# A change to a kernel

A Trainium2 kernel in raw Bass. Each change is traced through the code before it is run; then its result is given, and at the end why.

## The inputs

From the reference program:

~~~python
D_MODEL = 1024
BATCH = 1
SEQ = 1024
DEPTH = 1
DEC_BATCH = 8
DEC_SEQ = 4
PAST_LEN = 256
PAGE_SIZE = 128
HEAD_DIM = 64
W_FOX = D_MODEL // 4
W_NSA = D_MODEL // 4
W_HG = D_MODEL // 2
H_FOX = W_FOX // HEAD_DIM
H_NSA = W_NSA // HEAD_DIM
DK_HG = 128
DV_HG = 128
H_HG = W_HG // DV_HG
N_NSA_BRANCH_KV = 6
P_IN = 3 * W_FOX + H_FOX + W_NSA + N_NSA_BRANCH_KV * HEAD_DIM + 3 * H_NSA + 2 * H_HG * DK_HG + 2 * W_HG
Q_BLOCK = 128
FOX_FGATE_BIAS = 4.0
CMP_LEN = 32
CMP_STRIDE = 16
CMP_HIDDEN = 128
SLC_LEN = 64
SLC_TOPN = 16
N_LOCAL_FORCED = 2
WINDOW = 512
N_BUCKETS = 32
MAX_DIST = 128
HG_CHUNK = 64
N_EXPERTS = 16
N_GROUPS = 4
E_PER_GROUP = N_EXPERTS // N_GROUPS
TOPK = 2
D_EXPERT = 256
ALPHA = (2 * DEPTH) ** 0.25
BETA = (8 * DEPTH) ** -0.25
EPS = 1e-5
NEG = -1e30
BIG = 1e30
TINY = 1e-30
F32 = jnp.float32
kernel_name = 'hybrid_fox_nsa_hgrn2_grouped_moe_step'
~~~

The reference program's inputs, by name, type and shape:

~~~text
x_prompt: float32 [1, 1024, 1024]
x_sample: float32 [8, 4, 1024]
cache_fox_kv: float32 [1, 20, 128, 2, 4, 64]
cache_fox_logf: float32 [1, 20, 128, 4]
cache_nsa_kv: float32 [1, 20, 128, 4, 64]
state_nsa_win: float32 [1, 8, 256, 2, 64]
state_hgrn: float32 [1, 8, 4, 128, 128]
page_table: int32 [8, 2]
ln_in_g: float32 [1024]
ln_in_b: float32 [1024]
w_in: float32 [1, 1024, 3472]
b_in: float32 [1, 3472]
hg_lb_logits: float32 [1, 512]
hg_norm_g: float32 [1, 128]
nsa_cmp_w1: float32 [1, 2, 32, 64, 128]
nsa_cmp_w2: float32 [1, 2, 128, 64]
nsa_cmp_pe: float32 [1, 2, 32, 64]
rel_bias_table: float32 [32, 4]
w_out: float32 [1, 1024, 1024]
ln1_g: float32 [1, 1024]
ln1_b: float32 [1, 1024]
router_w: float32 [1024, 16]
router_bias: float32 [16]
exp_w1: float32 [1, 16, 1024, 256]
exp_w3: float32 [1, 16, 1024, 256]
exp_w2: float32 [1, 16, 256, 1024]
ln2_g: float32 [1, 1024]
ln2_b: float32 [1, 1024]
~~~

## The kernel

This version passes the check below. Parts that the changes do not touch are left out, as marked.

~~~python
import math
from contextlib import ExitStack
import numpy as np
import concourse.bass as bass
from concourse import mybir
F32 = mybir.dt.float32
I32 = mybir.dt.int32
ALU = mybir.AluOpType
ACT = mybir.ActivationFunctionType
AXX = mybir.AxisListType.X
P = 128
D = 1024
NC = D // P
# ... lines 14 to 16 left out
NTOK = SEQ + NS
NT = 9
# ... lines 19 to 22 left out
NE, FE = 16, 256
HR = 64
HALVES = NE + (2 * NTOK - NE) // HR
SEG = HALVES // 4
TILES = HALVES // 2
SLOTS = HALVES * HR
NLIM = -(-NTOK // HR)
assert HALVES == 4 * SEG
ALPHA = 2 ** 0.25
# ... lines 32 to 34 left out
TINY = 1e-30
# ... lines 36 to 55 left out
CONST = {}
def shape_constants():
# ... lines 58 to 73 left out
    q_of, bk = i // 32, i % 32
# ... lines 75 to 95 left out
    put("limits", np.tile(np.where(np.arange(NLIM) > 0, np.arange(NLIM) * float(HR), -1.0), (P, 1)))
    put("iota", np.tile(np.arange(P) * 1.0, (P, 1)))
    tokens = np.arange(NT)[None, :] * P + i[:, None]
    put("token_id", np.tile(np.where(tokens < NTOK, tokens, 0), (1, 2)))
    put("token", (np.arange(NT)[None, :] * P + i[:, None] < NTOK))
    put("logit_sum", (i[:, None] % 32 == np.arange(NE)[None, :]))
# ... lines 102 to 104 left out
    for n, m_ in enumerate(LEVELS):
# ... lines 106 to 118 left out
class Events:
    def __init__(self, nc, ctx, known):
        self.nc, self.ctx, self.known = nc, ctx, known
# ... lines 122 to 133 left out
class Engine:
# ... lines 135 to 138 left out
    def at(self, event):
        key, n = self.ev.known[event] if self.ev.known else ("counting", 1)
        return self.ev.sem(key), n
    def own(self):
        return self.ev.sem(self.last), self.ev.count[self.last]
    def done(self, *events):
        self.last = self.key
        return self.ev.add(self.key, 1, events)
# ... lines 147 to 162 left out
    def drained(self, ring, *events):
        return self.done(("drained", ring, self.jobs[ring]), *events)
def build(nc, t_in, t_out, known):
    ctx = ExitStack()
    with ctx:
        return program(nc, ctx, t_in, t_out, known)
def program(nc, ctx, I, O_, known):
    ev = Events(nc, ctx, known)
    arena = ctx.enter_context(nc.sbuf_tensor("arena", [P, 53200], F32))
    banks = {r: [ctx.enter_context(nc.psum_tensor(f"{r}{n}", [P, 512], F32))[:, :] for n in range(4)] for r in ("vec", "act")}
# ... lines 173 to 179 left out
        def take(self, n, *shape, dt=F32):
            a = arena[:, self.at:self.at + n]
            self.at += n
            assert self.at <= 53200, self.at
            if dt is not F32:
                a = a.bitcast(dt)
            if len(shape) == 1:
                a = a.rearrange("p (a b) -> p a b", a=shape[0])
            if len(shape) == 2:
                a = a.rearrange("p (a b c) -> p a b c", a=shape[0], b=shape[1])
            return a
# ... lines 191 to 194 left out
    C = {n: consts[:, a:a + w] for n, (a, w) in CONST.items()}
    ident, ones = C["ident"], C["ones"]
# ... lines 197 to 203 left out
    pt_sb, tabX = z.take(16, dt=I32), z.take(H)
# ... lines 205 to 223 left out
    b_v, lvmask, reset, bcol, ebl = z.take(512), z.take(1024, 8, dt=I32), z.take(NTOK), z.take(20), z.take(16)
# ... lines 225 to 247 left out
    S = [[z.take(1024) for _ in range(2)] for _ in range(2)]
# ... lines 249 to 259 left out
    zr = Zone(attention_end + NC * D)
    KC, VC, KCs, VCs, LFc = zr.take(64), zr.take(64), zr.take(120), zr.take(DB * 64, DB), zr.take(DB * NP * H, DB, NP)
    z = Zone(body + 4 * NTOK)
    X = z.take(NT * D, NT)
# ... lines 264 to 276 left out
    z.take(3 * NC * 512)
    Wd = Zone(body - 4 * NTOK).take(4 * 2 * D, 4, 2)
    rbias, rw = zr.take(NE), zr.take(NC * 32, NC)
    zk = Zone(53200 - DB * PAST)
    assert zr.at <= zk.at
    rs, csum = zr.take(NT * NE, NT), zr.take(10 * NE, 10)
    KK = zk.take(DB * PAST, DB, NP)
    rb, rm, r1, r2, slot = (zr.take(NT * NE, NT) for _ in range(5))
# ... lines 285 to 290 stand in the diff
    row_of, tile_of, row_token = zr.take(2 * NT), zr.take(2 * NT), zr.take(TILES, dt=I32)
# ... lines 292 to 297 stand in the diff
    xg = [X[:, n, :].rearrange("p (c n) -> p c n", c=NC) for n in range(4)]
    in_turn, before_it, upto = (zx.take(TILES * 8, TILES) for _ in range(3))
    in_place, ordered = zx.take(8 * P, 8), zx.take(8 * 40, 8, 5)
    marks = ordered.rearrange("p t v n -> p (t v n)")[:, 0:TILES * 8]
    turn_slot = zx.take(2 * NT)
    turn, over_turn, totals, starts = zx.take(2 * NT), zx.take(2 * NT), zx.take(TILES), zx.take(TILES)
    last_turn, place, place_tile, place_row = (zx.take(8) for _ in range(4))
    place_int, tile8_int, row8_int = (zx.take(8, dt=I32) for _ in range(3))
    order_int, order_c = zx.take(24, 3, dt=I32), zx.take(16, 2)
# ... lines 307 to 323 left out
    def unit_keys(kind, i):
        if kind == "cmp":
            return 0, min(8 * i + 7, NCMP), 1
        first = max(0, i - 4) if kind == "win" else 0
        return first * P, (i + 1 - first) * P, i + 1 - first
# ... lines 329 to 331 left out
    def score_chunks(i, kinds):
# ... lines 333 to 335 left out
        return [(j, a, min(512, unit_keys(kind, i)[1] - a)) for a in (0, 512) for j, kind in enumerate(kinds) if a < unit_keys(kind, i)[1]]
    def bias_pieces(h, i, kind, a, n):
        first, L, _ = unit_keys(kind, i)
# ... lines 339 to 367 left out
    def at_position(stream, j):
        return bass.ds(j + stream * SEG, 1)
    def load_gate_up(e, stream, expert, **only):
        slot, one = (stream + 1) % 4, bass.ds(expert, 1)
        for dst, src in ((Wgu[:, slot, :, 0:FE], I["exp_w1"]), (Wgu[:, slot, :, FE:], I["exp_w3"])):
            e.dma_start(dst, src[0, one].rearrange("e (c p) f -> p (e c) f", p=P), **only).then_inc(msem[f"gu{stream}_loaded"], 16)
    def load_down(e, stream, expert, **only):
        slot, one = (stream + 1) % 4, bass.ds(expert, 1)
        e.dma_start(Wd[:, slot], I["exp_w2"][0, one].rearrange("e (c p) f -> p (e c) f", p=P), **only).then_inc(msem[f"d{stream}_loaded"], 16)
    @block.sync
    def _(e):
        E = Engine(ev, e, "sync")
        xp, xs = I["x_prompt"][0], I["x_sample"].rearrange("b t d -> (b t) d")
        e.dma_start(onehot[0:33, :], I["bucket_rows"]).then_inc(*E.moved("bucket_in"))
        for t in range(NT):
            e.dma_start(X1[:rows(t), t, :], xp[t * P:(t + 1) * P] if t < 8 else xs).then_inc(*E.moved(f"x{t}_in"))
            if t == 2:
                e.dma_start(ident, I["consts"][:, 0:P]).then_inc(*E.moved("ident_in"))
                for n, name in enumerate(("ln_in_g", "ln_in_b")):
# ... lines 387 to 391 left out
        def load_w(k):
# ... lines 393 to 395 left out
            for a, c, n in ([w_blocks[0][x] for x in (1, 0, 2, 3)] if k == 0 else w_blocks[k]):
                e.dma_start(dst[:, :, a:a + n], w_view[:, :, c:c + n]).then_inc(*(E.moved(f"w{k % 2}_in", ("w_in", k)) if k else E.moved(f"first{a // P}_in", ("w_in", 0, a // P))))
# ... lines 398 to 441 left out
        def page_of(n):
            return bass.ds(e.value_load(pt_sb[0:1, n:n + 1], min_val=0, max_val=kvp.shape[0] - 1), 1)
# ... lines 444 to 471 left out
        e.dma_start(rw[:, :, 0:NE], I["router_w"].rearrange("(c p) n -> p c n", p=P)).then_inc(*E.moved("router_in"))
        e.dma_start(rbias, bcast(I["router_bias"], NE)).then_inc(*E.moved("router_in"))
# ... lines 474 to 500 left out
        load_gate_up(e, 0, 0)
        load_down(e, 0, 0)
        e.wait_ge(*E.at("x1 normalised"))
        e.dma_start(ln_g, bcast(I["ln2_g"][0], D)).then_inc(*E.moved("ln2_in"))
        e.dma_start(ln_b, bcast(I["ln2_b"][0], D)).then_inc(*E.moved("ln2_in"))
        e.wait_ge(*E.at("experts known"))
        def expert_at(stream, j):
            return e.value_load(ek_int[0:1, at_position(stream, j)], min_val=0, max_val=NE - 1)
# ... lines 509 to 515 stand in the diff
        def next_gate_up(j, p):
            first, second = ((stream, expert_at(stream, j), fresh_at(stream, j)) for stream in (p, 2 + p))
            e.wait_ge(msem["gu_filled"], 2 * j + p - 1)
            for stream, expert, fresh in (first, second):
                load_gate_up(e, stream, expert, cond=fresh)
        def next_down(j, p):
            first, second = ((stream, expert_at(stream, j), fresh_at(stream, j)) for stream in (p, 2 + p))
            e.wait_ge(msem["dn_filled"], 4 * j + 2 * p - 2)
            for stream, expert, fresh in (first, second):
                load_down(e, stream, expert, cond=fresh)
# ... lines 526 to 540 left out
    def _(e):
        E = Engine(ev, e, "tensor")
        E.banks = banks
        mm = e.matmul
# ... lines 545 to 552 left out
        def turn_normal(g):
            for t in GROUPS[g]:
                e.wait_ge(*E.at(("x normal", t)))
            for c in range(NC):
# ... lines 557 to 559 left out
                for n, t in enumerate(GROUPS[g]):
# ... lines 561 to 599 left out
        for n, piece in enumerate(pieces_of(0)):
# ... lines 601 to 689 left out
        def turn_sparse_keys(t):
# ... lines 691 to 693 left out
            for n, a in enumerate((0, 64, 256 if t % 2 else 192)):
# ... lines 695 to 749 left out
        def decay_rows(h):
            for g in range(2):
                e.wait_ge(*E.free("vec"))
                bk = E.bank("vec")
                for c in range(4):
                    lf = LF[:, 4 * g + c, h:h + 1].to_broadcast([P, P])
                    last = mm(bk[:, c * P:(c + 1) * P], lf, C["negtri"], start=True, stop=True)
                last.then_inc(*E.filled("vec"))
        def scores(d):
            h, i, kinds = PAIRS[d]
            for j, a, n in score_chunks(i, kinds):
                kind = kinds[j]
                first, L, nb = unit_keys(kind, i)
# ... lines 763 to 773 left out
        def transposes(d):
            h, i, kinds = PAIRS[d]
            e.wait_ge(*E.at(("probs", d)))
            for j, kind in enumerate(kinds):
# ... lines 778 to 785 left out
        def values(d):
# ... lines 787 to 797 left out
            else:
                bk = E.banks["summed"][0]
                first, L, nb = unit_keys("win", i)
# ... lines 801 to 866 left out
        def turn_sample_keys():
            e.wait_ge(*E.free("vec"))
            bk = E.bank("vec")
            for j, src in enumerate((fkv8[:NS, 0:P], fkv8[:NS, P:2 * P], nkvg8[:NS, 64:192], nkvg8[:NS, 256:384])):
# ... lines 871 to 888 left out
        def sample_biases():
# ... lines 890 to 893 left out
            mm(bk[:, 0:P], LFr[:, 0, :], C["negtri"], start=True, stop=True)
            mm(bk[:, P:2 * P], LFr[:, 0, :], C["negones"], start=True, stop=False)
            mm(bk[:, P:2 * P], LFr[:, 1, :], C["negtri"], start=False, stop=True)
            mm(bk[:, 2 * P:SK], LFr[:, 0, :], C["negones"][:, 0:NS], start=True, stop=False)
            mm(bk[:, 2 * P:SK], LFr[:, 1, :], C["negones"][:, 0:NS], start=False, stop=False)
            mm(bk[:, 2 * P:SK], LFn, C["s_negtri"], start=False, stop=True).then_inc(*E.filled("vec"))
            e.wait_ge(*E.free("vec"))
            bk = E.bank("vec")
            mm(bk[:, 0:SKC], TX, C["s_onehot"], start=True, stop=True).then_inc(*E.filled("vec"))
            e.wait_ge(*E.free("vec"))
            bk = E.bank("vec")
            mm(bk[:, 0:12], C["s_sel"][:NS, :], GT[:NS, 8, :], start=True, stop=True).then_inc(*E.filled("vec"))
# ... lines 906 to 1014 left out
        def sum_logits(g):
# ... lines 1016 to 1018 left out
            for n, t in enumerate(ROUTED[g]):
                last = mm(bk[:rows(t), n * NE:(n + 1) * NE], parts[:, n * P:n * P + rows(t)], C["logit_sum"], start=True, stop=True)
# ... lines 1021 to 1058 left out
        e.wait_ge(*E.at("choices"))
        e.wait_ge(*E.free("vec"))
        bk = E.bank("vec")
        n = NT * NE
        mm(bk[:, 0:n], C["before"], rm.rearrange("p t n -> p (t n)"), start=True, stop=False)
        mm(bk[:, 0:n], ones, csum[:, 0:NT, :].rearrange("p t n -> p (t n)"), start=False, stop=True)
        mm(bk[:, n:n + NE], ones, csum[:, NT, :], start=True, stop=True).then_inc(*E.filled("vec"))
        e.wait_ge(*E.free("vec"))
# ... lines 1067 to 1074 stand in the diff
        n = TILES * 8
        mm(order_bank[:, 0:n], C["before"], in_turn.rearrange("p k t -> p (k t)"), start=True, stop=False)
        mm(order_bank[:, 0:n], ones, before_it.rearrange("p k t -> p (k t)"), start=False, stop=True)
        mm(order_bank[:, n:n + TILES], ones, upto[:, :, 7], start=True, stop=True).then_inc(*E.done("turns summed"))
        def turn_rows(k, b, buffer):
            e.wait_ge(msem[f"x{b}_loaded"], 8 * k - 8 * b + 16)
            if after(k, 1):
                e.wait_ge(msem["xt_by_act"], k)
# ... lines 1083 to 1092 left out
        def gate_up(k, j, p):
# ... lines 1094 to 1099 left out
            for c in range(NC):
                for g in range(2):
                    o, slot = slice(HR * g, HR * g + HR), (2 * g + p + 1) % 4
                    last = mm(gu_bank[p][o], xgT[p][:, c, o], Wgu[:, slot, c, :], start=c == 0, stop=c == NC - 1)
            last.then_inc(msem["gu_filled"], 1)
        def down(k, j, p):
# ... lines 1106 to 1108 left out
            for half, done in enumerate(("y_left", "y_right")):
                e.wait_ge(msem[done], k + 1)
                for f in range(2):
                    for g in range(2):
                        o, slot = slice(HR * g, HR * g + HR), (2 * g + p + 1) % 4
# ... lines 1114 to 1118 left out
        e.wait_ge(*E.at("places known"))
        for t in range(8):
            last = mm(order_bank[:, 256:296], in_place[:, t, :], ordered[:, t].rearrange("p v n -> p (v n)"), start=t == 0, stop=t == 7)
        last.then_inc(*E.done("order known"))
# ... lines 1123 to 1141 left out
    def _(e):
        E = Engine(ev, e, "scalar")
        E.banks = banks
# ... lines 1145 to 1200 left out
        for n, piece in enumerate(pieces_of(0)):
# ... lines 1202 to 1300 left out
        for it in range(n + 3):
# ... lines 1302 to 1307 left out
            if 0 <= d < n:
                h, i, kinds = PAIRS[d]
                for j, kind in enumerate(kinds):
# ... lines 1311 to 1321 left out
            if it < n:
                h, i, kinds = PAIRS[it]
                for j, kind in enumerate(kinds):
                    _, L, _ = unit_keys(kind, i)
# ... lines 1326 to 1364 left out
        def router_exp(g):
# ... lines 1366 to 1370 left out
            last = act(rs[:, t:t + full, :], bk[:, 0:full * NE].rearrange("p (t n) -> p t n", n=NE), ACT.Exp, scale=-1.0)
            if full < n:
                last.then_inc(*E.done())
                last = act(rs[:NS, 8, :], bk[:NS, full * NE:n * NE], ACT.Exp, scale=-1.0)
# ... lines 1375 to 1417 left out
        e.wait_ge(*E.at("row tokens"))
# ... lines 1419 to 1425 left out
        def first_weighed(n):
            r, weight = (P, order_c[:, 0, n:n + 1]) if n < 8 else (NS, c12[:NS, 0, n:n + 1])
            e.wait_ge(*E.at(("gathered", n)))
            act(pair[n][0][:r], pair[n][0][:r], ACT.Copy, scale=weight).then_inc(*E.done(("first weighed", n)))
# ... lines 1430 to 1457 left out
    def _(e):
        E = Engine(ev, e, "vector")
        E.banks = banks
        tt, ts, stt, cp = e.tensor_tensor, e.tensor_scalar, e.scalar_tensor_tensor, e.tensor_copy
        def transposed(dst, tag, tiles=range(NT)):
            for t in tiles:
# ... lines 1464 to 1466 left out
                cp(dst[:, 0:4, t * P:t * P + r], bk.rearrange("p (c n) -> p c n", c=4)[:, :, 0:r]).then_inc(*E.drained("vec", tag))
        E.stage("ln0")
        e.memset(eps_col, EPS).then_inc(*E.done(("eps", 0)))
        e.memset(eps_out, EPS / ALPHA ** 2).then_inc(*E.done(("eps", 1)))
        e.memset(mv, 1.0).then_inc(*E.done())
        for g, tiles in enumerate(GROUPS):
# ... lines 1473 to 1485 left out
            ts(r, mv[:, tiles[0]:tiles[-1] + 1, 1], EPS, None, ALU.add).then_inc(*E.done(("variances", "ln0", g)))
            e.wait_ge(*E.at(("rstd", "ln0", g)))
            e.reciprocal(r, r).then_inc(*E.done())
            e.wait_ge(*E.own())
            for t in tiles:
                x, r = X1[:rows(t), t, :], rows(t)
                ts(x, x, mv[:r, t, 0:1], rstd[:r, t:t + 1], ALU.subtract, ALU.mult).then_inc(*E.done(("x normal", t)))
# ... lines 1493 to 1504 left out
        for c in range(0, NC, 2):
            e.wait_ge(*E.full("vec"))
            bk = E.job("vec")
            ts(xT[:, c, a:a + n], bk[:, 0:n], lncol[:, 0, c:c + 1], lncol[:, 1, c:c + 1], ALU.mult, ALU.add).then_inc(*E.drained("vec", "xT by vec"))
# ... lines 1509 to 1519 left out
        ts(bcolq[:, 1, :], bcolq[:, 0, :], -HD ** -0.5, None, ALU.mult).then_inc(*E.done())
        e.wait_ge(*E.own())
        ts(bcolq[:, 0, :], bcolq[:, 0, :], HD ** -0.5, None, ALU.mult).then_inc(*E.done("bcolq ready"))
# ... lines 1523 to 1525 left out
        for h in range(H):
# ... lines 1527 to 1531 left out
            stt(lev[0], hz, 0.0, ke, ALU.min, ALU.subtract).then_inc(*E.done())
# ... lines 1533 to 1545 left out
            cp(ebl[:, 0:8], skew(qe, P - 1, [P, 8])).then_inc(*E.done())
            cp(ebl[:, 8:16], skew(qe, SEQ + DS - 1, [DS, DB])).then_inc(*E.done(("ebl", h)))
# ... lines 1548 to 1553 left out
            for l in range(10):
# ... lines 1555 to 1564 left out
                if l == 1:
                    b_h = b_v[:, h * P:(h + 1) * P].unsqueeze(1)
                    for g in range(2):
                        e.wait_ge(*E.full("vec"))
                        bk = E.job("vec")
                        tt(V[:, 4 * g:4 * g + 4, :], bk.rearrange("p (c n) -> p c n", c=4), b_h.to_broadcast([P, 4, P]), ALU.add).then_inc(*E.drained("vec"))
# ... lines 1571 to 1588 left out
            tt(VM[:NS], vb, C["s_batch"][:NS].unsqueeze(2).to_broadcast([NS, DB, P]), ALU.mult).then_inc(*E.done(("VM", h)))
# ... lines 1590 to 1608 left out
            ts(hs, hs, 1.0, None, ALU.add).then_inc(*E.done())
            e.wait_ge(*E.own())
            e.reciprocal(hs, hs).then_inc(*E.done())
# ... lines 1612 to 1615 left out
            stt(oraw, oraw, bcol[:, 12:13], lev[1], ALU.mult, ALU.mult).then_inc(*E.done())
# ... lines 1617 to 1633 left out
        def pairs_of(bk, n, at):
            for kv in range(2):
                turned = bk[64 * kv:64 * kv + 64, 0:n].rearrange("p (w r two) -> p two r w", r=8, two=2)
                for odd in range(2):
                    last = cp(tokens2[64 * odd:64 * odd + 64, kv, :, at // 16:(at + n) // 16], turned[:, odd])
                    last.then_inc(*E.done(*([("pairs by vec", kv)] if odd else [])))
        def sparse_keys_turned(t):
# ... lines 1641 to 1643 left out
            cp(KT[64:128, 0, t * P:(t + 1) * P], bk[64:128, P:2 * P]).then_inc(*E.done())
            s = slice(0, 64) if t % 2 else slice(64, 128)
            cp(KW[s, t // 2 * P:(t // 2 + 1) * P], bk[s, 2 * P:3 * P]).then_inc(*E.drained("vec", "KT by vec"))
# ... lines 1647 to 1668 left out
        for src, dst in ((nkvg, tmp9[:, 0:8, :]), (nkvg8[:NS].rearrange("p (a n) -> p a n", a=1), tmp9[:NS, 8:9, :])):
            cp(dst[:, :, 0:4], src[:, :, 396:400]).then_inc(*E.done())
            cp(dst[:, :, 4:16], src[:, :, 384:396]).then_inc(*E.done("gate logits"))
        for k in range(2):
            cp(w2d[:, 64 * k:64 * k + 64], w2[:, 0, 0:64]).then_inc(*E.done())
# ... lines 1674 to 1676 left out
        stt(LF, tmp9[:, :, 0:4], 0.0, LF, ALU.min, ALU.subtract).then_inc(*E.done("LF ready"))
        ts(GT, GT, 1.0, None, ALU.add).then_inc(*E.done())
        e.memset(GI, 1.0).then_inc(*E.done())
        e.wait_ge(*E.own())
        for n, g in enumerate((1, 2, 0)):
            cp(skew(GI, n + 1, [16, 8], [4, H]), skew(GT, g, [12, 8], [3, H])).then_inc(*E.done())
        e.reciprocal(GT[:, 8, :], GT[:, 8, :]).then_inc(*E.done())
        def gelu_inner(kv):
# ... lines 1685 to 1688 left out
            cp(pc[:, kv:kv + 1], bk[:, 64:65]).then_inc(*E.done())
            e.wait_ge(*E.own())
            ts(x[:, 0:NCMP], bk[:, 0:NCMP], pc[:, kv:kv + 1], None, ALU.add).then_inc(*E.done())
            sampled = skew(bk, 66, [16, DB], [1, NCMPS])
            ts(x[:, NCMP:].rearrange("p (b n) -> p b n", b=DB), sampled, pc[:, kv:kv + 1], None, ALU.add).then_inc(*E.drained("vec"))
# ... lines 1694 to 1696 left out
            ts(u, u, 0.044715, 1.0, ALU.mult, ALU.add).then_inc(*E.done())
            e.wait_ge(*E.own())
            tt(u, u, x, ALU.mult).then_inc(*E.done(("gelu inner", kv)))
        def gelu_outer(kv):
# ... lines 1701 to 1703 left out
            ts(u, u, 1.0, None, ALU.add).then_inc(*E.done())
            e.wait_ge(*E.own())
            e.reciprocal(u, u).then_inc(*E.done())
            e.wait_ge(*E.own())
            tt(x, x, u, ALU.mult).then_inc(*E.done(("cmp hidden", kv)))
        def compressed_values():
            e.wait_ge(*E.full("vec"))
            bk = E.job("vec")
            cp(VC[:NCMP, :], bk[:NCMP, 0:64]).then_inc(*E.drained("vec"))
            e.wait_ge(*E.full("vec"))
            bk = E.job("vec")
            cp(VCs[:NCMPS], bk[:NCMPS].rearrange("p (b d) -> p b d", b=DB)).then_inc(*E.drained("vec", "VC ready"))
        E.stage("attn")
        def decay_rows(h):
            e.wait_ge(*E.own())
            c_ = cumf[h % 2]
            for g in range(2):
                e.wait_ge(*E.full("vec"))
                bk = E.job("vec")
                for c in range(4):
# ... lines 1724 to 1726 left out
                    i = ts(c_[:, n * P:(n + 1) * P], bk[:, c * P:(c + 1) * P], -1.0, carry, ALU.mult, ALU.add)
                    i.then_inc(*(E.done() if c < 3 else E.drained("vec", ("cumf", h))))
        def scores(d):
# ... lines 1730 to 1738 left out
            for j, a, n in score_chunks(i, kinds):
# ... lines 1740 to 1743 left out
                for x, (o, w, bias) in enumerate(pieces):
# ... lines 1745 to 1755 left out
        def normalise(d):
# ... lines 1757 to 1759 left out
            stt(sm_[:, 2:4], sm_[:, 0:2], TINY, skew(GI, 16 * i + 4 * h + 2 * (d % 2), [1, 2]), ALU.max, ALU.mult).then_inc(*E.done())
            e.wait_ge(*E.own())
            e.reciprocal(sm_[:, 2:4], sm_[:, 2:4]).then_inc(*E.done(("factors", d)))
            e.wait_ge(*E.own())
            for j, kind in enumerate(kinds):
                s = score_tiles(d)[j][:, 0:unit_keys(kind, i)[1]]
                ts(s, s, sm_[:, 2 + j:3 + j], None, ALU.mult).then_inc(*E.done(("probs", d)))
# ... lines 1767 to 1794 left out
        def sample_operands():
# ... lines 1796 to 1798 left out
            for h in range(H):
                s = slice(64 * (h % 2), 64 * (h % 2) + 64)
                q = QTs[:, h, :].rearrange("p (b q) -> p b q", q=DS)
                cp(skew(QSall[s, h // 2, :], 4 * h, [16, DB], [1, DS]), q[0:64]).then_inc(*E.done())
                for s in (slice(0, 64), slice(64, 128)):
                    cp(skew(QNall[s, :], 4 * h, [16, DB], [1, DS]), q[64:128]).then_inc(*E.done())
            e.wait_ge(*E.own())
            for c in range(2):
                cp(skew(QS[:, c, 0, :], 0, [64, DB // 2], [48, 2], [1, 16]), QSall[:, c, :].rearrange("p (b two r) -> p b two r", two=2, r=16)).then_inc(*E.done())
            cp(skew(QN[:, 0, :], 0, [64, DB // 2], [48, 2], [1, 16]), QNall.rearrange("p (b two r) -> p b two r", two=2, r=16)).then_inc(*E.done())
            bhq = "p (b h q) -> p b h q"
            for j in range(NP):
                cp(LFr[:, j, :].rearrange(bhq, b=DB, h=H), skew(LFc[:, 0, j, :], 0, [NP * H, DB], [1, H], [0, DS])).then_inc(*E.done())
            cp(LFn[:NS].rearrange(bhq, b=DB, h=H), skew(LF[:NS, 8, :], 0, [0, DB], [1, H], [0, DS])).then_inc(*E.done())
            tt(TX.rearrange(bhq, b=DB, h=H), skew(tabX, 0, [0, DB], [1, H], [0, DS]),
               C["s_expand"].rearrange(bhq, b=DB, h=H), ALU.mult).then_inc(*E.done("sample operands"))
        def sample_keys():
            e.wait_ge(*E.full("vec"))
            bk = E.job("vec")
            cp(KTn, bk[:, 0:P].rearrange("p (c n) -> p c n", c=4)).then_inc(*E.drained("vec", "sample keys"))
        def sample_biases():
            e.wait_ge(*E.full("vec"))
            bk = E.job("vec")
            tt(f_bias, bk[:, 0:SK], C["s_mask"][:, 0:SK], ALU.add).then_inc(*E.drained("vec"))
            e.wait_ge(*E.full("vec"))
            bk = E.job("vec")
            tt(s_bias, bk[:, 0:SKC], C["s_mask"], ALU.add).then_inc(*E.drained("vec"))
            e.wait_ge(*E.full("vec"))
            bk = E.job("vec")
            tt(sg.rearrange("p (g h) -> p g h", g=3), bk[:, 0:12].rearrange("p (h g) -> p g h", g=3),
               C["s_head"].unsqueeze(1).to_broadcast([P, 3, H]), ALU.mult).then_inc(*E.drained("vec"))
            e.wait_ge(*E.own())
            e.tensor_reduce(gsel[:, 0:3], sg.rearrange("p (g h) -> p g h", g=3), AXX, ALU.add).then_inc(*E.done())
        def sample_scores():
            e.wait_ge(*E.own())
            for k in range(4):
# ... lines 1835 to 1841 left out
                ts(sm[:, k:k + 1], sm[:, 4 + k:5 + k], -1.0, None, ALU.mult).then_inc(*E.done(("sample scores", k)))
        def sample_probs():
            for k in range(4):
                w = SK if k < 3 else NCMPS
                e.wait_ge(*E.at(("sample exp", k)))
                ts(ss[:, 4 + k:5 + k], ss[:, k:k + 1], TINY, None, ALU.max).then_inc(*E.done())
                e.wait_ge(*E.own())
                e.reciprocal(ss[:, 4 + k:5 + k], ss[:, 4 + k:5 + k]).then_inc(*E.done())
                e.wait_ge(*E.own())
                gate = None if k == 0 else gsel[:, (1, 2, 0)[k - 1]:(1, 2, 0)[k - 1] + 1]
                if k:
                    ins = ts(Ss[k][:, 0:w], Ss[k][:, 0:w], ss[:, 4 + k:5 + k], gate, ALU.mult, ALU.mult)
                else:
                    ins = ts(Ss[k][:, 0:w], Ss[k][:, 0:w], ss[:, 4 + k:5 + k], None, ALU.mult)
                ins.then_inc(*E.done(("sample probs", k)))
        def sample_sums():
            e.wait_ge(*E.full("vec"))
            bk = E.job("vec")
            cp(fox_sums, bk).then_inc(*E.drained("vec"))
            e.wait_ge(*E.full("vec"))
            bk = E.job("vec")
            cp(sparse_sums, bk[:, 0:P]).then_inc(*E.drained("vec", "sample sums"))
        def sample_outputs():
            e.wait_ge(*E.full("vec"))
            bk = E.job("vec")
            for h in range(H):
                s = slice(64 * (h % 2), 64 * (h % 2) + 64)
                src = skew(bk[s, :], P * (h // 2) + 4 * h, [2 * P, 2], [32, 4], [1, DS])
                ins = cp(oTs[0:64, h, :].rearrange("p (a b q) -> p a b q", a=2, q=DS), src)
# ... lines 1871 to 1873 left out
            for h in range(H):
                for n in range(2):
                    src = skew(bk[64 * n:64 * n + 64, :], 4 * h, [32, 4], [1, DS])
                    ins = cp(oTs[64:128, h, 16 * n:16 * n + 16].rearrange("p (b q) -> p b q", q=DS), src)
                    ins.then_inc(*(E.done() if h < 3 or n == 0 else E.drained("vec", "sample attention done")))
        def add_residual(t, half):
# ... lines 1880 to 1884 left out
            stt(x, x, ALPHA, bk[:r], ALU.mult, ALU.add).then_inc(*E.drained("vec"))
            e.wait_ge(*E.own())
            e.bn_stats(stats[:r, t, 6 * half:6 * half + 6], x).then_inc(*E.done())
        def add_sample_residual():
# ... lines 1889 to 1891 left out
            for g in range(4):
                x = X[:NS, 8, 256 * g:256 * g + 256]
                stt(x, x, ALPHA, bk[32 * g:32 * g + 32, 0:256], ALU.mult, ALU.add).then_inc(*(E.done() if g < 3 else E.drained("vec")))
# ... lines 1895 to 1897 left out
        def normalise_tile(tag, t, name, eps):
# ... lines 1899 to 1902 left out
            ts(rstd[:r, t:t + 1], mv[:r, t, 1:2], eps, None, ALU.add).then_inc(*E.done(("variance", tag, t)))
            e.wait_ge(*E.at(f"{tag}_in"))
            stt(x, x, mv[:r, t, 0:1], ln_g[:r], ALU.subtract, ALU.mult).then_inc(*E.done())
            e.wait_ge(*E.own())
            if t == 7:
                transposed(x1T, ("x1T by vec", 8), [8])
                e.wait_ge(*E.at(("deviation", tag, t)))
                e.reciprocal(rstd[:, 7:8], rstd[:, 7:8]).then_inc(*E.done())
# ... lines 1911 to 1913 left out
            stt(x, x, rstd[:r, t:t + 1], ln_b[:r], ALU.mult, ALU.add).then_inc(*E.done((name, t)))
        def step(ins, *ev_):
            ins.then_inc(*E.done(*ev_))
            e.wait_ge(*E.own())
        def first_best(scores_, n, best, out):
            w = [P, scores_.shape[1], n]
            step(e.tensor_reduce(best, scores_, AXX, ALU.max))
            step(tt(out, scores_, best.unsqueeze(2).to_broadcast(w), ALU.is_equal))
            step(tt(out, out, C["iota16"][:, 0:n].unsqueeze(1).to_broadcast(w), ALU.mult))
            step(e.tensor_reduce(best, out, AXX, ALU.min))
            step(tt(out, out, best.unsqueeze(2).to_broadcast(w), ALU.is_equal))
        def route(tiles):
            o, n = slice(tiles[0], tiles[-1] + 1), len(tiles)
            b3 = [P, n, NE]
            s_, b_, m_, g_, gm_, t_ = rs[:, o], rb[:, o], rm[:, o], rg[:, o], rgm[:, o], rt1[:, o]
            e.wait_ge(*E.at(("router exp", ROUTED.index(tiles))))
            step(ts(s_, s_, 1.0, None, ALU.add))
            step(e.reciprocal(s_, s_))
            step(tt(b_, s_, rbias.unsqueeze(1).to_broadcast(b3), ALU.add))
            pairs = b_.rearrange("p t (g j k) -> p (t g) j k", g=4, j=2)
            high, both = (x.rearrange("p t (g j k) -> p k (t g) j", g=4, j=2) for x in (m_, r1[:, o]))
# ... lines 1935 to 1941 left out
            step(ts(gm_, gm_, -2 * MASKED, MASKED, ALU.mult, ALU.add))
            limit = gm_.rearrange("p t g -> p (t g)").unsqueeze(2).to_broadcast([P, 4 * n, 4])
            b4 = b_.rearrange("p t (g j) -> p (t g) j", g=4)
            step(tt(b4, b4, limit, ALU.min))
            first_best(b_, NE, t_, r1[:, o])
            step(stt(b_, r1[:, o], 2 * MASKED, b_, ALU.mult, ALU.add))
            first_best(b_, NE, t_, r2[:, o])
            if 8 in tiles:
                valid = C["token"][:, 8:9].to_broadcast([P, NE])
                for r in (r1, r2):
                    step(tt(r[:, 8], r[:, 8], valid, ALU.mult))
            step(tt(m_, r1[:, o], r2[:, o], ALU.add))
# ... lines 1954 to 1956 left out
        for t in SERVED:
            if t == 3:
                e.memset(rs, 0.0).then_inc(*E.done())
                e.memset(rw[:, :, NE:], 0.0).then_inc(*E.done("router zeros"))
# ... lines 1961 to 1990 left out
        transposed(x1T, ("x1T by vec", 7), [7])
        route(ROUTED[2])
        b3 = [P, NT, NE]
        e.wait_ge(*E.full("vec"))
        bk = E.job("vec")
        step(cp(cnt, bk[:, NT * NE:(NT + 1) * NE]))
        big = [P, NE, NLIM]
        over = rcmp.rearrange("p q n -> p (q n)")[:, 0:NE * NLIM].rearrange("p (n t) -> p n t", n=NE)
# ... lines 1999 to 2009 stand in the diff
        e.wait_ge(*E.own())
        for n, r in enumerate((r1, r2)):
            step(tt(rb, r, slot, ALU.mult))
            step(e.tensor_reduce(s12[:, n, :], rb, AXX, ALU.add))
        s18 = s12.rearrange("p n t -> p (n t)")
        i18 = s_int.rearrange("p n t -> p (n t)")
        step(cp(i18, s18))
        for dst, whole, op, by in ((tile_of, tile_int, ALU.logical_shift_right, 6), (row_of, row_int, ALU.bitwise_and, HR - 1)):
            step(ts(whole, i18, by, None, op))
            step(cp(dst, whole))
        for n in range(2):
            x = slice(n * NT, (n + 1) * NT)
            for dst, width, at in ((in_tile, HALVES, tile_of), (in_row, HR, row_of)):
                w = [P, NT, width]
                step(tt(dst[:, x], C["iota"][:, 0:width].unsqueeze(1).to_broadcast(w), at[:, x].unsqueeze(2).to_broadcast(w), ALU.is_equal))
# ... lines 2025 to 2035 stand in the diff
        step(stt(turn, tile_of, 2.0, over_turn, ALU.mult, ALU.add))
        for limit, less in ((2 * SEG, 2 * SEG + 1), (3 * SEG, 2 * SEG - 1)):
            step(ts(over_turn, tile_of, float(limit), -float(less), ALU.is_ge, ALU.mult))
            step(tt(turn, turn, over_turn, ALU.add))
        step(tt(last_turn, turn[:, 0:8], turn[:, NT:NT + 8], ALU.max))
        e.memset(marks, 1.0).then_inc(*E.done())
        e.wait_ge(*E.own())
        e.memset(skew(marks, 0, [8, TILES]), 0.0).then_inc(*E.done())
        step(ts(over_turn, tile_of, 2.0 * SEG, float(HR), ALU.is_ge, ALU.mult))
        step(stt(over_turn, turn, float(P), over_turn, ALU.mult, ALU.add))
        step(tt(turn_slot, over_turn, row_of, ALU.add))
        step(cp(i18, turn_slot))
        slots = turn_slot.rearrange("p (n t) -> p n t", n=2)
        w = [P, TILES, 8]
# ... lines 2050 to 2062 stand in the diff
                e.wait_ge(msem["gu_filled"], k - 1)
            cp(xgT[b][:, 4:8, :], xt_bank[1].rearrange("p (c n) -> p c n", c=4)).then_inc(msem["xt_by_vec"], 1)
        def silu(k, b):
            g, u = gu_bank[b][:, 0:FE], gu_bank[b][:, FE:]
            e.wait_ge(msem["exp_done"], k + 1)
            ts(eb[b], eb[b], 1.0, None, ALU.add).then_inc(msem["silu_steps"], 1)
            e.wait_ge(msem["silu_steps"], 3 * k + 1)
            e.reciprocal(eb[b], eb[b]).then_inc(msem["silu_steps"], 1)
            e.wait_ge(msem["silu_steps"], 3 * k + 2)
# ... lines 2072 to 2074 left out
        def output(k, b, buffer):
# ... lines 2076 to 2078 left out
            for half, done in enumerate(("y_left", "y_right")):
                e.wait_ge(msem["dn_filled"], 2 * k + 1 + half)
                stt(ysb[b][:, half, :], rows_[:, half * 512:half * 512 + 512], ALPHA, dn_bank[half], ALU.mult, ALU.add).then_inc(msem[done], 1)
        def places():
            w = [P, TILES, 8]
            e.wait_ge(*E.at("turns summed"))
            step(cp(totals, order_bank[:, TILES * 8:TILES * 9]))
            step(e.tensor_tensor_scan(starts, ones[:, 0:TILES], totals, 0.0, ALU.mult, ALU.add))
            step(tt(starts, starts, totals, ALU.subtract))
            step(tt(before_it, order_bank[:, 0:TILES * 8].rearrange("p (k t) -> p k t", t=8), starts.unsqueeze(2).to_broadcast(w), ALU.add))
            step(tt(before_it, before_it, in_turn, ALU.mult))
            step(e.tensor_reduce(place, before_it.rearrange("p k t -> p t k"), AXX, ALU.add))
            step(cp(place_int, place))
            step(ts(tile8_int, place_int, 7, None, ALU.logical_shift_right))
            step(ts(row8_int, place_int, P - 1, None, ALU.bitwise_and))
            step(cp(place_tile, tile8_int))
            step(cp(place_row, row8_int))
            w = [P, 8, P]
            step(tt(in_place, C["iota"].unsqueeze(1).to_broadcast(w), place_row.unsqueeze(2).to_broadcast(w), ALU.is_equal))
            w = [P, 8, 8]
            for v, column in enumerate((C["token_id"], slots[:, 0], slots[:, 1], c12[:, 0], c12[:, 1])):
                step(tt(ordered[:, :, v, :], C["iota"][:, 0:8].unsqueeze(1).to_broadcast(w), place_tile.unsqueeze(2).to_broadcast(w), ALU.is_equal))
                step(tt(ordered[:, :, v, :], ordered[:, :, v, :], column[:, 0:8].unsqueeze(2).to_broadcast(w), ALU.mult))
            E.ev.at["places known"] = (E.key, E.ev.count[E.key])
# ... lines 2103 to 2105 left out
        def weighed_sum(n):
            r, a, b = operands(n)
            weight = order_c[:, 1, n:n + 1] if n < 8 else c12[:NS, 1, n:n + 1]
            e.wait_ge(*E.at(("gathered", n)))
            e.wait_ge(*E.at(("first weighed", n)))
            step(stt(b, b, weight, a, ALU.mult, ALU.add))
# ... lines 2112 to 2115 left out
        def norm(n):
            r, a, b = operands(n)
            if n == 0:
                e.wait_ge(*E.at("ln2_in"))
            step(stt(b, b, mv[:r, n, 0:1], ln_g[:r], ALU.subtract, ALU.mult))
            e.wait_ge(*E.at(("deviation", n)))
            step(e.reciprocal(rstd[:r, n:n + 1], rstd[:r, n:n + 1]))
            step(stt(b, b, rstd[:r, n:n + 1], ln_b[:r], ALU.mult, ALU.add), ("y normalised", n))
        def finish(n):
            if n:
                norm(n - 1)
# ... lines 2127 to 2132 stand in the diff
        step(cp(order_int, order_bank[:, 256:280].rearrange("p (v n) -> p v n", v=3)))
        step(cp(order_c, order_bank[:, 280:296].rearrange("p (v n) -> p v n", v=2)), "order ready")
        def two_tiles(i, odd):
            for b in range(2):
                k = 2 * i + 1 + b
                rows_turned(k + 1, b)
                if isinstance(k, int) and k >= FIRST + 2:
                    finish(k - FIRST - 2)
# ... lines 2141 to 2160 left out
    def _(e):
        E = Engine(ev, e, "gpsimd")
        tt = e.tensor_tensor
# ... lines 2164 to 2201 left out
        for d, (h, i, kinds) in enumerate(PAIRS):
            if d % 16 == 0:
                if h == 0:
                    e.wait_ge(*E.at(("cumf", h)))
                    tt(foxdiag[h % 2], cumf[h % 2].rearrange("p (t k) -> p t k", t=8), C["diagmask"].unsqueeze(1).to_broadcast([P, 8, P]), ALU.add).then_inc(*E.done(("foxdiag", h)))
            if d % 16 == 9 and h + 1 < H:
                e.wait_ge(*E.at(("cumf", h + 1)))
                tt(foxdiag[(h + 1) % 2], cumf[(h + 1) % 2].rearrange("p (t k) -> p t k", t=8), C["diagmask"].unsqueeze(1).to_broadcast([P, 8, P]), ALU.add).then_inc(*E.done(("foxdiag", h + 1)))
# ... lines 2210 to 2219 left out
        def fetch(k):
            e.indirect_dma_start(xg[k % 4].rearrange("p c n -> p (c n)"), None, x1_rows,
                                 bass.IndirectOffsetOnAxis(ap=row_token[:, k % 2 * SEG + k // 2:k % 2 * SEG + k // 2 + 1], axis=0)).then_inc(msem[f"x{k % 2}_loaded"], 16)
# ... lines 2223 to 2236 left out
        e.wait_ge(*E.at("row tokens"))
# ... lines 2238 to 2270 left out
def kernel(**inputs):
# ... lines 2272 to 2276 left out
    known = None
    for _ in range(2):
        nc = bacc.Bacc("TRN2", target_bir_lowering=False, num_devices=1)
        t_in = {n: nc.dram_tensor(f"in_{n}", a.shape, mybir.dt.from_np(a.dtype), kind="ExternalInput").ap() for n, a in arrays.items()}
        t_out = {n: nc.dram_tensor(f"out_{n}", s, F32, kind="ExternalOutput").ap() for n, s in OUTPUTS}
        known = build(nc, t_in, t_out, known)
    r = run_bass_kernel_spmd(nc, [{f"in_{n}": a for n, a in arrays.items()}], core_ids=[0])
    return tuple(r.results[0][f"out_{n}"] for n, _ in OUTPUTS)
~~~

## The check

Each version is built for the chip and then run in the instruction-level simulator with its race detector on. The run must end, and the outputs must be finite and agree with the reference within bounds. A version can fail by a data race, a semaphore race, a deadlock, NaN or inf, wrong values, a read of memory that it has not written, or a refusal by the build. The simulator fills memory that was never written with NaN and refuses most reads of bytes that still belong to an earlier tile.

## Change 1, to the kernel above

~~~diff
--- before.py
+++ after.py
@@ -285,6 +285,7 @@
     rg, rgm, rt1, rt2 = zr.take(NT * 4, NT), zr.take(NT * 4, NT), zr.take(NT), zr.take(NT)
     parts = zr.take(512)
     cnt, ntl, cum = zr.take(NE), zr.take(NE), zr.take(NE)
+    ek_first, ek_first_int = zr.take(4), zr.take(4, dt=I32)
     ek, change = zr.take(HALVES), zr.take(HALVES)
     c12, s12 = zr.take(2 * NT, 2), zr.take(2 * NT, 2)
     s_int, ek_int, change_int = zr.take(2 * NT, 2, dt=I32), zr.take(HALVES, dt=I32), zr.take(HALVES, dt=I32)
@@ -292,6 +293,7 @@
     row_int, tile_int = zr.take(2 * NT, dt=I32), zr.take(2 * NT, dt=I32)
     zi, zx = Zone(z.at), Zone(z.at)
     in_row, in_tile = zi.take(2 * NT * HR, 2 * NT), zi.take(2 * NT * HALVES, 2 * NT)
+    zi.take(8 * TILES)
     rcmp = zi.take(HALVES * NE, HALVES)
     hid, hT = [zx.take(FE) for _ in range(2)], [zx.take(2 * P, 2) for _ in range(2)]
     eb = [zx.take(FE) for _ in range(2)]
@@ -509,7 +511,7 @@
         def fresh_at(stream, j):
             return e.value_load(change_int[0:1, at_position(stream, j)], min_val=0, max_val=1)
         for stream in (2, 1, 3):
-            expert = expert_at(stream, 0)
+            expert = e.value_load(ek_first_int[0:1, stream:stream + 1], min_val=0, max_val=NE - 1)
             load_gate_up(e, stream, expert)
             load_down(e, stream, expert)
         e.wait_ge(*E.at("changes known"))
@@ -1067,8 +1069,7 @@
         bk = E.bank("vec")
         for x in range(2 * NT):
             e.wait_ge(*E.at(("rows placed", x // NT)))
-            for g in range(2):
-                last = mm(bk[HR * g:HR * g + HR, 0:TILES], in_row[:, x, :], in_tile[:, x, TILES * g:TILES * (g + 1)], start=x == 0, stop=x == 2 * NT - 1)
+            last = mm(bk[0:HR, 0:HALVES], in_row[:, x, :], in_tile[:, x, :], start=x == 0, stop=x == 2 * NT - 1)
         last.then_inc(*E.filled("vec"))
         e.wait_ge(*E.emptied("act"))
         e.wait_ge(*E.at("turns counted"))
@@ -1999,11 +2000,12 @@
         step(tt(over, cnt.unsqueeze(2).to_broadcast(big), C["limits"].unsqueeze(1).to_broadcast(big), ALU.is_gt))
         step(e.tensor_reduce(ntl, over, AXX, ALU.add))
         step(e.tensor_tensor_scan(cum, ones[:, 0:NE], ntl, 0.0, ALU.mult, ALU.add))
-        tn = [P, HALVES, NE]
-        step(tt(rcmp, cum.unsqueeze(1).to_broadcast(tn), C["iota"][:, 0:HALVES].unsqueeze(2).to_broadcast(tn), ALU.is_le))
-        step(e.tensor_reduce(ek, rcmp, AXX, ALU.add))
-        step(ts(ek, ek, NE - 1.0, None, ALU.min))
-        step(cp(ek_int, ek), "experts known")
+        starts4 = C["iota"][:, 0:HALVES].rearrange("p (g j) -> p g j", g=4)[:, :, 0]
+        first = [P, 4, NE]
+        step(tt(rcmp[:, 0:4], cum.unsqueeze(1).to_broadcast(first), starts4.unsqueeze(2).to_broadcast(first), ALU.is_le))
+        step(e.tensor_reduce(ek_first, rcmp[:, 0:4], AXX, ALU.add))
+        step(ts(ek_first, ek_first, NE - 1.0, None, ALU.min))
+        step(cp(ek_first_int, ek_first), "experts known")
         step(tt(cnt, cum, ntl, ALU.subtract))
         step(ts(cnt, cnt, float(HR), None, ALU.mult))
         tt(slot, bk[:, 0:NT * NE].rearrange("p (t n) -> p t n", n=NE), cnt.unsqueeze(1).to_broadcast(b3), ALU.add).then_inc(*E.drained("vec"))
@@ -2025,11 +2027,11 @@
                 if dst is in_tile:
                     step(tt(dst[:, x], dst[:, x], C["token_id"][:, x].unsqueeze(2).to_broadcast(w), ALU.mult))
             E.ev.at[("rows placed", n)] = (E.key, E.ev.count[E.key])
-        step(tt(change[:, 1:], ek[:, 1:], ek[:, 0:HALVES - 1], ALU.not_equal))
-        step(cp(change_int[:, 1:], change[:, 1:]), "changes known")
         e.wait_ge(*E.full("vec"))
         bk = E.job("vec")
-        cp(row_token, bk[:, 0:TILES]).then_inc(*E.drained("vec", "row tokens"))
+        cp(row_token[0:HR], bk[0:HR, 0:TILES]).then_inc(*E.done())
+        cp(row_token[HR:P], bk[0:HR, TILES:HALVES]).then_inc(*E.drained("vec", "row tokens"))
+        e.wait_ge(*E.own())
         for n in ("hidden_done", "ht_done", "y_left", "y_right"):
             e.sem_inc(msem[n], 1)
         step(ts(over_turn, tile_of, float(SEG), 1.0 - 2 * SEG, ALU.is_ge, ALU.mult))
@@ -2050,13 +2052,13 @@
         step(tt(in_turn, C["iota"][:, 0:TILES].unsqueeze(2).to_broadcast(w), last_turn.unsqueeze(1).to_broadcast(w), ALU.is_equal))
         step(e.tensor_tensor_scan(upto.rearrange("p k t -> p (k t)"), marks, in_turn.rearrange("p k t -> p (k t)"), 0.0, ALU.mult, ALU.add))
         step(tt(before_it, upto, in_turn, ALU.subtract), "turns counted")
-        for n, r in enumerate((r1, r2)):
-            step(tt(rb, r, rs, ALU.mult))
-            step(e.tensor_reduce(c12[:, n, :], rb, AXX, ALU.add))
-        step(tt(rt1, c12[:, 0, :], c12[:, 1, :], ALU.add))
-        step(ts(rt1, rt1, TINY, None, ALU.max))
-        step(e.reciprocal(rt1, rt1))
-        step(stt(c12, c12, 1 / ALPHA, rt1.unsqueeze(1).to_broadcast([P, 2, NT]), ALU.mult, ALU.mult), "weights known")
+        tn = [P, HALVES, NE]
+        step(tt(rcmp, cum.unsqueeze(1).to_broadcast(tn), C["iota"][:, 0:HALVES].unsqueeze(2).to_broadcast(tn), ALU.is_le))
+        step(e.tensor_reduce(ek, rcmp, AXX, ALU.add))
+        step(ts(ek, ek, NE - 1.0, None, ALU.min))
+        step(cp(ek_int, ek))
+        step(tt(change[:, 1:], ek[:, 1:], ek[:, 0:HALVES - 1], ALU.not_equal))
+        step(cp(change_int[:, 1:], change[:, 1:]), "changes known")
         def rows_turned(k, b):
             e.wait_ge(msem["xt_filled"], 2 * k + 2)
             if after(k, 2):
@@ -2127,6 +2129,13 @@
             weighed_sum(n)
         rows_turned(0, 0)
         rows_turned(1, 1)
+        for n, r in enumerate((r1, r2)):
+            step(tt(rb, r, rs, ALU.mult))
+            step(e.tensor_reduce(c12[:, n, :], rb, AXX, ALU.add))
+        step(tt(rt1, c12[:, 0, :], c12[:, 1, :], ALU.add))
+        step(ts(rt1, rt1, TINY, None, ALU.max))
+        step(e.reciprocal(rt1, rt1))
+        step(stt(c12, c12, 1 / ALPHA, rt1.unsqueeze(1).to_broadcast([P, 2, NT]), ALU.mult, ALU.mult), "weights known")
         places()
         silu(0, 0)
         e.wait_ge(*E.at("order known"))
~~~

### Trace

1. The hunks in order.
 - New `ek_first` and `ek_first_int`, 4 words each, in zone `zr`.
 - `zi.take(8 * TILES)` moves `rcmp` up.
 - Sync takes the first experts of streams 2, 1, 3 from `ek_first_int`.
 - Tensor makes one matmul per `x` into `bk[0:HR, 0:HALVES]`.
 - Vector signals "experts known" after a four-entry search.
 - `row_token` is filled by two copies, then a wait on `E.own()`; the old "changes known" lines leave.
 - The full `ek`, `ek_int`, `change`, `change_int` work lands after "turns counted", in the old place of the weights.
 - The `c12` weights move behind `rows_turned(1, 1)`, before `places()`.

2. Constants. NTOK is 1024 + 32 = 1056. HALVES is 16 + 2096 // 64 = 48, so SEG = 12 and TILES = 24. NT = 9, so there are 18 matmul trips.

3. Zone arithmetic, counted in words from `z.at`. In `zi`: `in_row` takes 18 * 64 = 1152 (0 to 1152), `in_tile` takes 18 * 48 = 864 (1152 to 2016), the pad 192 (2016 to 2208), and `rcmp` 768 (2208 to 2976). In `zx`: `hid` 0 to 512, `hT` 512 to 1024, `eb` 1024 to 1536, `in_turn` 1536 to 1728, `before_it` 1728 to 1920, `upto` 1920 to 2112, `in_place` 2112 to 3136, `ordered` 3136 to 3456, the turn vectors above that. Does the late `rcmp` write destroy something live? "turns counted" hands `in_turn`, `before_it` and `upto` to tensor, all below 2112. Unpadded, `rcmp` would have begun at 2016, inside `upto`. With the pad it lies only under `in_place`, which `places()` writes later on the same engine, after `step` waits. `marks` begins at 3136, above 2976. No live overlap among the printed names.

4. The four-entry search. `starts4` views `iota[0:48]` as 4 by 12 and keeps column 0: values 0, 12, 24, 36. `at_position(stream, 0)` was `0 + stream * SEG`, the same four positions. `rcmp[:, 0:4]` is [P, 4, 16]; the reduction over X gives [P, 4], the shape of `ek_first`. The clamp to 15 and the cast match the old lines. Each passes through `step`, which increments and waits. `over`, sharing `rcmp`, was consumed by the stepped reduction into `ntl`. Sync waits on "experts known", carried by the final cast, before it loads `ek_first_int[0:1, stream:stream + 1]`. All four words were written, on every partition.

5. Who now reads `ek_int`? `expert_at` and `fresh_at` serve `next_gate_up` and `next_down`; the printed first-load loop no longer calls `expert_at`. Sync passes `e.wait_ge(*E.at("changes known"))` right after that loop. That event now belongs to the last late cast, and `cp(ek_int, ek)` is an earlier step on the same engine. Is `cum` still intact that late? After the scan it is only read, by the four-entry search and by `tt(cnt, cum, ntl, ...)`, which writes `cnt`. `change_int` column 0 was unwritten before as well; position 0 is stream 0 with j = 0, and stream 0 is loaded with expert 0 before the search. The calls themselves are left out, but the set of written elements is unchanged.

6. Matmul. Trip 0 has `start` true on [64, 48]; trip 9 accumulates; trip 17 stops. The stationary operand is [P, 64] and the moving [P, 48], with 48 fp32 columns inside one bank. The old pair of groups in different quadrants becomes one group, so no `start` can clear another's bits. The output at [r, h] is the token at row r of half h. "rows placed" 0 precedes trips 0 to 8 and 1 precedes trips 9 to 17.

7. Copies. The old bank put half `24 * g + k` at partition `64 * g + r`, column k. New: `row_token[0:HR]` takes columns 0 to 23 and `row_token[HR:P]` columns 24 to 47. Values agree. May input partitions 0-63 feed output 64-127? Start partitions are separate fields of the operands, and the accepted `cp(tokens2[64 * odd:64 * odd + 64, ...], turned[:, odd])` moves between 64-partition halves. Each copy has one PSUM input and an SBUF output, and no partition-stepping later dimension.

8. Does a waiter on "row tokens" see the first copy? The first uses `E.done()`, the second `E.drained("vec", "row tokens")`; `drained` calls `done`, which adds 1 under the engine's current key. The event count therefore includes both increments, so it needs both copies. The Trainium skill's VectorE material says same-engine order alone is not visibility; here a counted wait provides it. Tensor uses that bank again only behind its wait on "turns counted", likewise past the first copy. The gpsimd fetch begins behind "row tokens".

9. Write after read on `in_tile`: `in_turn` (1536) is written after `e.wait_ge(*E.full("vec"))`, which follows trip 17. Order kept.

10. Moved weights. They read `r1`, `r2`, `rs` and write `rb`, `rt1`, `c12`. The printed lines between old and new place write turn vectors, `rcmp`, `ek` names and `xgT`; `xgT`'s allocation is left out. `places()` reads `c12` directly after the final `step`, and scalar's weighing sits behind `("gathered", n)`.

11. Could the move lock? `rows_turned(0, 0)` waits for `xt_filled` 2 and `rows_turned(1, 1)` for 4. Those need tensor's `turn_rows`, which waits on fetched rows and, for later k, on scalar's `xt_by_act`. No printed wait in that chain names "weights known". Tensor needs "places known" only for the order matmuls, after vector has both rows. Only sync waits on "changes known" itself, now later, and vector reaches it after waiting for the row-token matmuls, which need "rows placed". The `sem_inc` calls remain before any use of those counts.

12. Space: `zr` grows by 8 words, 32 bytes per partition, and `rcmp` ends below the top of `zx`. The total cannot be formed from the printed lines.

13. Weighing: the riskiest access is the late full-width `rcmp` write while tensor reads `in_turn`, `before_it` and `upto`; `zi.take(8 * TILES)` closes it. The second is the two-part `row_token`, closed by the counted drain. Scalar waits in omitted lines leave slight doubt. A pass is forecast.

Verdict before the run: it passes the check (chance of passing: 85 in 100).

### Result

The version passed the check. It also gave the right result on a Trainium2 chip.

## Why change 1 passed

A near version failed with a data race:

~~~text
RaceCondition: Single-core race (core 0)
READ(arena) without proper synchronization with prior op WRITE(arena) which is DVE instruction #1512, but this READ is only synchronized with DVE instructions through #1511.
Prior Instruction I-10933 : DVE TensorTensor wait:S[p5_by_vector]>=281 out=[dt.float32@arena_set+45957:[[53200, 128], [1, 768]]] in=[dt.float32@arena_set+52799:[[53200, 128], [0, 48], [1, 16]], dt.float32@arena_set+1691:[[53200, 128], [1, 48], [0, 16]]] op=AluOpType.is_le  update:S[p5_by_vector]++1
[cut]
~~~

From that version to this one:

~~~diff
--- before.py
+++ after.py
@@ -294,4 +294,5 @@
     zi, zx = Zone(z.at), Zone(z.at)
     in_row, in_tile = zi.take(2 * NT * HR, 2 * NT), zi.take(2 * NT * HALVES, 2 * NT)
+    zi.take(8 * TILES)
     rcmp = zi.take(HALVES * NE, HALVES)
     hid, hT = [zx.take(FE) for _ in range(2)], [zx.take(2 * P, 2) for _ in range(2)]
~~~

The easiest place to break was the late full search. `step(tt(rcmp, cum.unsqueeze(1).to_broadcast(tn), ...))` now follows the step that signals "turns counted", while tensor may still be reading `in_turn`, `before_it` and `upto[:, :, 7]`. No wait holds the write for those matmuls, so only disjoint addresses protect it: `zi.take(8 * TILES)` adds 192 words before `rcmp`.

In words from `z.at`, `in_row` and `in_tile` end at 2016 and `upto` spans 1920 to 2112. Padded, `rcmp` spans 2208 to 2976. That lies under `in_place`, which vector writes later, behind its own waits.

The near version differs only by that line. Its message names a DVE `is_le` write of 768 words at 45957 with inputs of 48 by 16, which is this `rcmp` write. With `rcmp` at 2016, `z.at` is 43941, `upto` covers 45861 to 46053, and the overlap is 96 words, k from 12 to 23. The cut message does not name the reader; likely it is `mm(order_bank[:, n:n + TILES], ones, upto[:, :, 7], ...)`, whose wait reaches the step just before #1512. `in_turn` and `before_it` end below 2016.

The deciding rule, from the message: the read must be ordered with that write. The addresses come from the code.

The trace in hindsight. The forecast was right, and step 3 decided it: it put unpadded `rcmp` at 2016, inside `upto`, and the padded one at 2208 to 2976. The near run's address and 768-word size agree with that.

Step 10 is false where it says the lines between the old and new place "write turn vectors". Those are written before "turns counted"; between the two places vector writes `rcmp`, `ek`, `ek_int`, `change`, `change_int` and its `xgT` half. Its conclusion stands.

Steps 5, 10 and 11 leaned on left-out lines: the calls of `next_gate_up` and `next_down`, `xgT`'s allocation, and scalar and tensor waits. The pass in the simulator settles the doubt about a lock there; the right result on the chip is for that run.

To carry over. When a step is moved past the signal that hands buffers to another engine, recompute in words where its scratch lies against every buffer that engine still reads, since zones that start at the same word overlap without any wait between them.
